# A change to a kernel

A Trainium2 kernel in Tile. Each change is traced through the code before it is run; then its result is given, and at the end why.

## The inputs

From the reference program:

~~~python
D_MODEL = 1024
BATCH = 1
SEQ = 1024
DEPTH = 1
DEC_BATCH = 8
DEC_SEQ = 8
PAST_LEN = 512
PAGE_SIZE = 128
N_BRANCH = 4
MIX_W = D_MODEL // 4
SB_HEADS = 4
SB_HD = MIX_W // SB_HEADS
SB_BLOCK = 128
SB_BIAS_INIT = -7.0
CONV_W = 3
RW_HD = 64
RW_HEADS = MIX_W // RW_HD
RW_DECAY_LORA = 32
RW_A_LORA = 32
RW_G_LORA = 64
RW_COLS = 3 * MIX_W + RW_DECAY_LORA + RW_A_LORA + RW_G_LORA
RW_GN_EPS = 64e-5
CHUNK = 128
SGU_GROUPS = 4
SGU_GD = MIX_W // SGU_GROUPS
N_MEM = 256
X_HEADS = 4
X_HD = D_MODEL // X_HEADS
D_FF = 4 * D_MODEL
ALPHA = (2 * DEPTH) ** 0.25
BETA = (8 * DEPTH) ** -0.25
LN_EPS = 1e-5
OFF_B = 3 * MIX_W
OFF_C = 6 * MIX_W
OFF_D = OFF_C + RW_COLS
IN_COLS = OFF_D + 2 * MIX_W
kernel_name = 'stickbreak_conv_rwkv7_sgu_hybrid_step'
~~~

The reference program's inputs, by name, type and shape:

~~~text
x_prompt: float32 [1, 1024, 1024]
x_sample: float32 [8, 8, 1024]
mem_prompt: float32 [1, 256, 1024]
cache_k: float32 [1, 40, 128, 4, 64]
cache_v: float32 [1, 40, 128, 4, 64]
page_table: int32 [8, 4]
cache_mem_k: float32 [1, 8, 256, 4, 256]
cache_mem_v: float32 [1, 8, 256, 4, 256]
state_conv: float32 [1, 8, 2, 256]
state_wkv: float32 [1, 8, 4, 64, 64]
state_shift: float32 [1, 8, 896]
w_in: float32 [1, 1024, 2944]
sb_bias: float32 [1, 4]
w_gate: float32 [1, 1024, 4096]
b_gate: float32 [1, 4096]
w_branch: float32 [1, 4, 256, 1024]
w_o: float32 [1, 1024, 1024]
conv_w: float32 [1, 3, 256]
rw_mu: float32 [1, 896]
rw_w0: float32 [1, 256]
rw_w2: float32 [1, 32, 256]
rw_a0: float32 [1, 256]
rw_a2: float32 [1, 32, 256]
rw_g2: float32 [1, 64, 256]
rw_kk: float32 [1, 256]
rw_ka: float32 [1, 256]
rw_rk: float32 [1, 4, 64]
rw_gn_g: float32 [1, 256]
rw_gn_b: float32 [1, 256]
sgu_ln_g: float32 [1, 256]
sgu_ln_b: float32 [1, 256]
sgu_ws: float32 [1, 4, 128, 128]
sgu_b: float32 [1, 4, 128]
w_mq: float32 [1, 1024, 1024]
w_mk: float32 [1, 1024, 1024]
w_mv: float32 [1, 1024, 1024]
w_mo: float32 [1, 1024, 1024]
w_up: float32 [1, 1024, 4096]
w_down: float32 [1, 4096, 1024]
ln1_g: float32 [1, 1024]
ln1_b: float32 [1, 1024]
ln2_g: float32 [1, 1024]
ln2_b: float32 [1, 1024]
ln3_g: float32 [1, 1024]
ln3_b: float32 [1, 1024]
~~~

## The kernel

This version passes the check below. Parts that the changes do not touch are left out, as marked.

~~~python
from contextlib import ExitStack
import numpy as np
import concourse.bass as bass
import concourse.tile as tile
from concourse import mybir
F32 = mybir.dt.float32
F32R = mybir.dt.float32r
I32 = mybir.dt.int32
AF = mybir.ActivationFunctionType
ALU = mybir.AluOpType
AX = mybir.AxisListType
PSUM = bass.MemoryType.PSUM
DRAM = bass.MemoryType.DRAM
T = 1088
NP = 1024
CH = ((0, 384), (384, 384), (768, 320))
DEC = float(np.exp(-0.5))
ALPHA = float(2.0 ** 0.25)
C_BG, C_CONV, C_MU, C_W0, C_A0, C_KK, C_KA, C_RK, C_GNG, C_GNB, C_SB = 0, 32, 38, 45, 47, 49, 51, 53, 55, 57, 59
NVEC = 63
CTEMPS = 7
ABUFS = 4
EARLY, LATE = (1, 3), (2, 0)
HR = (slice(0, 64), slice(64, 128))
def sv(a, x):
    return a.rearrange("p (s x) -> p s x", x=x)
MEM0, MEM1, MEM2 = 2, 0, 2
UNITS = dict(first=8, pre=1, blk=1, u1=1, u2=0, uw=0, chain=1, chain2=0, smp=1, norm=1, d0=1, d1=1, zp=1, zo=1, ysp=1, z=1, wt=0)
class Kern:
    def __init__(self, ctx, tc, I, O, dbg=None):
        self.ctx, self.tc, self.nc, self.I, self.O, self.dbg = ctx, tc, tc.nc, I, O, dbg
        self.wk2 = False
    def pool(self, name, bufs=1, **kw):
        if kw.get("space") is not DRAM:
            kw["reuse_waits"] = "tile"
        return self.tc.tile_pool(name=name, bufs=bufs, **kw)
    def g(self, name, shape=None, pool=None, dtype=F32):
        return (pool or self.gp).tile(shape or [128, 1152], dtype, name=name, tag="g")
    def mm_ps(self, name="mm"):
        self.mmi += 1
        return self.mmp[self.mmi % len(self.mmp)].tile([128, 512], F32, name=name, tag="mm")
    def wk_ps(self, name="wk", tag="wk"):
        return self.psw.tile([128, 512], F32, name=name, tag=tag, bufs=2 if tag == "wk" and self.wk2 else None)
    def act_tables(self, *after):
        ld = self.nc.scalar.preload_act_table_set("natural_log_exp_and_others")
        for a in after:
            self.tc.add_manual_dep(ld.ins, a.ins.name, mybir.DependencyInfo(mybir.DependencyClass.NoSync, mybir.DependencyReason.DATA),
                                   reason="the functions before it are in another set")
    def split_w(self, src, eng=None, pool=None):
# ... lines 50 to 52 left out
        else:
            self.wi += 1
            ph, pl = self.wp[self.wi % len(self.wp)]
        raw = self.wraw.tile([128, 1024], F32, name="wraw", tag="raw")
        nc.sync.dma_start(raw, src)
        hi = ph.tile([128, 1024], F32R, name="whi", tag="hi")
        lo = pl.tile([128, 1024], F32R, name="wlo", tag="lo")
        nc.scalar.copy(hi, raw)
        (eng or self.lo_eng).tensor_sub(lo, raw, hi.bitcast(F32))
        return hi, lo
    def gemm_b(self, ps, n, w, x, kts=8, first=True, last=True):
        nc = self.nc
        steps = []
        for kt in range(kts):
            (wh, wl), (xh, xl) = w(kt), x(kt)
            steps += [(wh, xh), (wh, xl), (wl, xh)]
        for i, (a, b) in enumerate(steps):
            nc.tensor.matmul(ps[:, :n], a, b, start=first and i == 0, stop=last and i == len(steps) - 1)
    def gemm_a(self, ps, n, t, act, w, kts=8):
        nc = self.nc
        steps = []
        for kt in range(kts):
            ah, al = act(kt, t)
            wh, wl = w(kt)
            steps += [(ah, wh), (ah, wl)] if t == 8 else [(ah, wh), (al, wh), (ah, wl)]
        for i, (a, b) in enumerate(steps):
            nc.tensor.matmul(ps[:, :n], a, b, start=i == 0, stop=i == len(steps) - 1)
    @staticmethod
    def chunk_act(hi, lo):
        def f(kt, t):
            c, o = (2, 256) if t == 8 else (t // 3, (t % 3) * 128)
            return hi[c][:, kt, o:o + 128], (None if t == 8 else lo[c][:, kt, o:o + 128])
        return f
    def split_act(self, ps, hi, lo, c, kt, off, n):
        nc = self.nc
        nc.scalar.copy(hi[c][:, kt, off:off + n], ps)
        nc.vector.tensor_sub(lo[c][:, kt, off:off + n], ps, hi[c][:, kt, off:off + n].bitcast(F32))
        e = off + n
        if c == 2 and e == 320:
            nc.vector.tensor_copy(hi[2][:, kt, 320:384], lo[2][:, kt, 256:320].bitcast(F32))
    def run(self):
        tc, nc, I, O = self.tc, self.nc, self.I, self.O
# ... lines 95 to 98 left out
        self.wraw = ctx.enter_context(self.pool("wraw", 2))
# ... lines 100 to 102 left out
        ident = self.ident = const.tile([128, 128], F32, name="ident")
        vec = self.vec = const.tile([128, NVEC], F32, name="vec")
        eps = self.eps = const.tile([128, 4], F32, name="eps")
# ... lines 106 to 113 left out
        self.hC = self.dr.tile([128, 7, 1097], F32, name="hC")
        self.hD = self.dr.tile([128, 9, 512], F32, name="hD")
        self.qk = self.dr.tile([4, 128, T], F32, name="qk")
        self.vA = self.dr.tile([2, 128, 1152], F32, name="vA")
        self.br = [self.dr.tile([2, 128, T], F32, name=f"br{i}") for i in range(4)]
        self.early = {i: self.dr.tile([8, 128, T], F32, name=f"gate{i}") for i in EARLY}
        self.mkv = self.dr.tile([2, 128, 2048], F32, name="mkv")
        self.bonus = self.dr.tile([128, 2, T], F32, name="bonus")
        self.x1d = self.dr.tile([9, 128, 1024], F32, name="x1d")
# ... lines 123 to 126 left out
        cc = s_c.enter_context(self.pool("cC", side="right"))
        self.psw = s_c.enter_context(self.pool("psc", 1, space=PSUM))
        self.psa = s_c.enter_context(self.pool("psa", 1, space=PSUM))
        self.wk2 = True
        self.h_c(cc)
        self.units = self.fillers()
        self.branch_c(cc)
        self.wk2 = False
        s_c.close()
        s_a = ExitStack()
# ... lines 137 to 139 left out
        self.psw = s_a.enter_context(self.pool("psA", 1, space=PSUM))
# ... lines 141 to 143 left out
        self.ab = s_a.enter_context(self.pool("aslots", ABUFS, side="right"))
# ... lines 145 to 154 left out
        self.psw = s_m.enter_context(self.pool("psg", 3, space=PSUM))
# ... lines 156 to 159 left out
        self.psw = ctx.enter_context(self.pool("psw2", 4, space=PSUM))
        self.rest(act, w)
    def fill(self, step):
        for _ in range(UNITS[step] if step else 1000):
            if next(self.units, None) is None:
                break
    def fillers(self):
# ... lines 167 to 170 left out
        with self.pool("early", 4) as ep:
# ... lines 172 to 176 left out
            for i in EARLY:
                for u in self.gate_early(ep, i):
                    yield u
                    k += 1
                    if k > MEM1 and k % MEM2 == 0 and next(mem, None):
                        yield 1
    def load_x(self, c):
        nc, I = self.nc, self.I
        n = CH[c][1]
        for k in range(8):
            rv = self.ct("xraw").rearrange("p r n -> p (r n)")[:, :n]
            nc.sync.dma_start(rv, I[f"x{c}"][:, k, :])
            nc.scalar.copy(self.xhi[c][:, k, :n], rv)
            nc.vector.tensor_sub(self.xlo[c][:, k, :n], rv, self.xhi[c][:, k, :n].bitcast(F32))
        if c == 2:
            nc.vector.tensor_copy(self.xhi[2][:, :, 320:384], self.xlo[2][:, :, 256:320].bitcast(F32))
    def h_tile(self, src, chunks=(0, 1, 2), w=None):
        hi, lo = w or self.split_w(src)
        for c in chunks:
            c0, n = CH[c]
            ps = self.mm_ps()
            self.gemm_b(ps, n, lambda kt: (hi[:, kt * 128:kt * 128 + 128], lo[:, kt * 128:kt * 128 + 128]),
                        lambda kt: (self.xhi[c][:, kt, :n], self.xlo[c][:, kt, :n]))
            yield c, c0, n, ps
    def h_a(self):
        nc, I, O = self.nc, self.I, self.O
        for m in range(4):
            st = self.g("stA", pool=self.db)
            for c, c0, n, ps in self.h_tile(I["w_in"][7 + m]):
                nc.scalar.copy(st[:, c0:c0 + n], ps[:, :n])
                if c < 2:
                    yield 1
            if m < 2:
                nc.gpsimd.dma_start(self.qk[m], st[:, :T])
            else:
                nc.gpsimd.dma_start(self.qk[m], st[:, :T])
                nc.gpsimd.dma_start(O["kT"][m - 2], st[:, :T])
            yield 1
        w = [self.split_w(I["w_v"][j]) for j in range(2)]
        wv = lambda kt: tuple(a[:, (kt % 4) * 256:(kt % 4) * 256 + 256] for a in w[kt // 4])
        st = [self.g("stv", [128, 9, 128], self.db) for _ in range(2)]
        for t in range(9):
# ... lines 219 to 228 left out
            if t < 8:
                yield 1
        for pr in range(2):
            nc.gpsimd.dma_start(self.vA[pr], st[pr].rearrange("p a b -> p (a b)"))
            nc.gpsimd.dma_start(O["v"][pr], st[pr].rearrange("p a b -> p (a b)"))
        yield 1
    def sb_chunk(self, ps, w, bias, carry, mask):
        nc = self.nc
        z, e = (self.ab.tile([128, 512], F32, name=x, tag=x) for x in ("z", "e"))
        nc.scalar.activation(z[:, :w], ps, AF.Identity, scale=0.125, bias=bias)
        nc.vector.tensor_scalar(e[:, :w], z[:, :w], 40.0, None, op0=ALU.min)
        if mask:
            mo, mw, m, neg = mask
            nc.gpsimd.tensor_add(z[:, mo:mo + mw], z[:, mo:mo + mw], neg)
        nc.scalar.activation(e[:, :w], e[:, :w], AF.Exp)
        nc.scalar.activation(e[:, :w], e[:, :w], AF.Ln, bias=self.eps[:, 2:3])
        nc.vector.tensor_max(e[:, :w], z[:, :w], e[:, :w])
        if mask:
            nc.vector.tensor_mul(e[:, mo:mo + mw], e[:, mo:mo + mw], m)
        rev = e[:, :w][:, ::-1]
        nc.vector.tensor_tensor_scan(rev, rev, rev, carry if carry is not None else 0.0, op0=ALU.add, op1=ALU.max)
        nc.vector.tensor_sub(z[:, :w], z[:, :w], e[:, :w])
        nc.scalar.activation(z[:, :w], z[:, :w], AF.Exp)
        return z, e
    def branch_a(self, ca):
        nc, I = self.nc, self.I
        am = ca.tile([128, 518], F32, name="am")
        nc.sync.dma_start(am, I["amask"])
        pt = ca.tile([128, 40], I32, name="pt")
        nc.sync.dma_start(pt, I["page_table"])
        ptf = ca.tile([128, 40], F32, name="ptf")
        nc.vector.tensor_copy(ptf, pt)
        nc.vector.tensor_scalar(ptf[:, 0:32], ptf[:, 0:32], 128.0, am[:, 512:513], op0=ALU.mult, op1=ALU.add)
        nc.vector.tensor_scalar(ptf[:, 32:40], ptf[:, 32:40], 32.0, am[:, 513:514], op0=ALU.mult, op1=ALU.add)
        rows = pt
        nc.vector.tensor_copy(rows, ptf)
        own = []
        for pr in range(2):
            qs = ca.tile([128, 64], F32, name="qs", tag="qs", bufs=2)
            nc.sync.dma_start(qs, self.qk[pr][:, NP:T])
            qb = ca.tile([128, 4, 4, 16], F32, name=f"qb{pr}")
# ... lines 270 to 273 left out
            kv = ca.tile([128, 192], F32, name=f"kv{pr}")
            nc.sync.dma_start(kv[:, 0:64], self.qk[2 + pr][:, NP:T])
            nc.sync.dma_start(kv[0:64, 64:192], self.vA[pr][0:64, NP:1152])
            qc = ca.tile([128, 8, 16], F32, name=f"qc{pr}")
            for par in range(2):
                nc.vector.tensor_copy(qc[:, par::2, :], qb[:, :, 3 * par, :])
            own.append((qb, kv, qc.rearrange("p s r -> p (s r)")))
        bias = ca.tile([128, 1], F32, name="sbb")
        nc.vector.tensor_mul(bias, self.vec[:, C_SB:C_SB + 1], am[:, 514:515])
        for h in range(1, 4):
            nc.vector.scalar_tensor_tensor(bias, self.vec[:, C_SB + h:C_SB + h + 1], am[:, 514 + h:515 + h], bias, op0=ALU.mult, op1=ALU.add)
        wP = ca.tile([128, 4, 8, 2, 16], F32, name="wP")
        for pr in range(2):
            if pr == 0:
                nc.gpsimd.memset(wP, 0.0)
            self.sample_a(pr, own, bias, am, rows, wP)
            kT, v = self.gp.tile([128, NP], F32, name="kT", tag="kT"), self.gp.tile([128, 8, 128], F32, name="v", tag="v")
            nc.sync.dma_start(kT, self.qk[2 + pr][:, 0:NP])
            nc.sync.dma_start(v.rearrange("p a b -> p (a b)"), self.vA[pr][:, 0:NP])
            for i4 in range(2):
                qT = self.gp.tile([128, 512], F32, name="qT", tag="qT")
                nc.sync.dma_start(qT, self.qk[pr][:, i4 * 512:i4 * 512 + 512])
                yo = self.ab.tile([128, 4, 128], F32, name="yo", tag="yo", bufs=1)
                for i in range(4 * i4, 4 * i4 + 4):
                    n = (i + 1) * 128
                    yps = self.wk_ps("yps", "y")
                    carry = [None, None]
                    for o in range(i // 4 * 512, -1, -512):
                        w = min(512, n - o)
                        zps = [self.psw.tile([128, 512], F32, name="z", tag="z", bufs=1) for _ in range(2)]
                        for hh in range(2):
                            nc.tensor.matmul(zps[hh][:, :w], qT[HR[hh], i % 4 * 128:i % 4 * 128 + 128], kT[HR[hh], o:o + w], start=True, stop=True)
                        for hh in range(2):
                            wt, S = self.sb_chunk(zps[hh][:, :w], w, self.vec[:, C_SB + 2 * pr + hh:C_SB + 2 * pr + hh + 1], carry[hh],
                                                  (i * 128 - o, 128, am[:, 0:128], am[:, 128:256]) if carry[hh] is None else None)
                            first, carry[hh] = carry[hh] is None, S[:, 0:1]
                            self.fill("z")
                            wT = self.ab.tile([128, 4, 128], F32, name="wT", tag="wT")
                            ps = self.transpose_sb([wt[:, j * 128:j * 128 + 128] for j in range(w // 128)])
                            nc.vector.tensor_copy(wT[:, :w // 128, :], ps[:, :w].rearrange("p (j q) -> p j q", q=128))
                            self.fill("wt")
                            for j in range(w // 128):
                                nc.tensor.matmul(yps[:, HR[hh]], wT[:, j, :], v[:, o // 128 + j, HR[hh]], start=first and hh == 0 and j == 0,
                                                 stop=o == 0 and hh == 1 and j == w // 128 - 1)
                    nc.vector.tensor_copy(yo[:, i % 4, :], yps[:, 0:128])
                yT = self.ab.tile([128, 512], F32, name="wT", tag="wT")
                nc.vector.tensor_copy(yT, self.transpose_sb([yo[:, j, :] for j in range(4)]))
                nc.gpsimd.dma_start(self.br[0][pr, :, i4 * 512:i4 * 512 + 512], yT)
    def transpose_sb(self, blocks):
        ps = self.psw.tile([128, 512], F32, name="wtp", tag="wtp", bufs=1)
        for j, b in enumerate(blocks):
            self.nc.tensor.transpose(ps[:b.shape[-1], j * 128:j * 128 + 128], b, self.ident)
        return ps
    def gather(self, t, src, rows, j):
        self.nc.gpsimd.indirect_dma_start(t, None, src, bass.IndirectOffsetOnAxis(ap=rows[:, j:j + 1], axis=0))
    def sample_a(self, s4, own, bias, am, rows, wP):
        nc, I = self.nc, self.I
        zp = self.psw.tile([128, 512], F32, name="zp", tag="d", bufs=1)
        q32 = lambda pr, s: own[pr][0][:, 2 * s4 + s // 2, 2 * (s % 2):2 * (s % 2) + 2, :].rearrange("p a b -> p (a b)")
        for p in range(2):
            for j in range(4):
                k2 = self.ab.tile([128, 512], F32, name="kp", tag="wT")
                for s in (2 * p, 2 * p + 1):
                    kp = k2[:, 256 * (s % 2):256 * (s % 2) + 256]
                    self.gather(kp, I["kpages"], rows, 16 * s4 + 4 * s + j)
                    for pr in range(2):
                        r = 64 * pr + 32 * p
                        nc.tensor.matmul(zp[r:r + 32, 128 * j:128 * j + 128], q32(pr, s), kp[:, 128 * pr:128 * pr + 128],
                                         start=s % 2 == 0, stop=s % 2 == 1)
                if j % 2:
                    self.fill("zp")
        zo = self.wk_ps("zo", "y")
        for pr in range(2):
            nc.tensor.matmul(zo[64 * pr:64 * pr + 64, 0:64], own[pr][2][:, 64 * s4:64 * s4 + 64], own[pr][1][:, 0:64], start=True, stop=True)
        m0 = 256 + 128 * s4
        wo, S = self.sb_chunk(zo[:, 0:64], 64, bias, None, (0, 64, am[:, m0:m0 + 64], am[:, m0 + 64:m0 + 128]))
        wp, _ = self.sb_chunk(zp, 512, bias, S[:, 0:1], None)
        self.fill("zo")
        ps = self.transpose_sb([wp[:, u::4] for u in range(4)])
        src = ps.rearrange("p (a s r) -> p a s r", s=2, r=16)
        dst = wP.rearrange("p u a s r -> p (u a) s r").rearrange("p (c t) s r -> p c (t s) r", t=2)
        for par in range(2):
            nc.vector.tensor_copy(dst[:, :, 3 * par, :], src[:, :, par, :])
        wTo = self.ab.tile([64, 128], F32, name="wTo", tag="yos", bufs=2)
        nc.vector.tensor_copy(wTo, self.transpose_sb([wo[:, 0:64]])[0:64, 0:128])
        y = self.psw.tile([128, 512], F32, name="ysp", tag="d", bufs=1)
        for pr in range(2):
            nc.tensor.matmul(y[64 * pr:64 * pr + 64, 0:128], wTo[:, 64 * pr:64 * pr + 64], own[pr][1][0:64, 64:192], start=True, stop=False)
        for s in range(4):
            vp = self.ab.tile([128, 4, 256], F32, name="vp", tag="vp", bufs=2)
            self.gather(vp.rearrange("p u f -> p (u f)"), I["vpages"], rows, 32 + 4 * s4 + s)
            self.fill("ysp")
            for u in range(4):
                for pr in range(2):
                    r = 64 * pr + 32 * (s // 2)
                    nc.tensor.matmul(y[r:r + 32, 0:128], wP[:, u, 4 * pr + s].rearrange("p a b -> p (a b)"), vp[:, u, 128 * pr:128 * pr + 128],
                                     start=False, stop=s % 2 == 1 and u == 3)
        ys = self.ab.tile([128, 128], F32, name="ys", tag="yos", bufs=2)
        nc.vector.tensor_copy(ys, y[:, 0:128])
        ps = self.transpose_sb([ys])
        yo = self.ab.tile([128, 64], F32, name="yos", tag="yos", bufs=2)
        for hh in range(2):
            nc.vector.tensor_copy(sv(yo[HR[hh]], 8), ps[HR[hh], 0:128].rearrange("p (s h q) -> p s h q", h=2, q=8)[:, :, hh, :])
        nc.gpsimd.dma_start(self.br[0][:, :, NP + 32 * s4:NP + 32 * s4 + 32].rearrange("r p n -> p r n"), yo.rearrange("p (r n) -> p r n", r=2))
    def branch_b(self):
        nc, I, O, db = self.nc, self.I, self.O, self.db
        for pr in range(2):
            col = lambda j: self.vec[:, C_CONV + 2 * j + pr:C_CONV + 2 * j + pr + 1]
            zp = self.g("zp", pool=db)
            smp = zp[:, 1026:1106].rearrange("p (s x) -> p s x", x=10)
            nc.vector.memset(zp[:, 0:2], 0.0)
            stc = self.sm.tile([128, 16], F32, name="stc", tag="stc")
            nc.sync.dma_start(stc, I["conv0"][pr])
            nc.vector.tensor_copy(smp[:, :, 0:2], stc.rearrange("p (s x) -> p s x", x=2))
            gc = self.g("gc", pool=db)
            for c, c0, n, ps in self.h_tile(I["w_in"][11 + 2 + pr]):
                nc.scalar.copy(gc[:, c0:c0 + n], ps[:, :n])
                yield 1
            for c, c0, n, ps in self.h_tile(I["w_in"][11 + 4 + pr]):
                m = min(n, NP - c0)
                nc.vector.tensor_mul(zp[:, 2 + c0:2 + c0 + m], gc[:, c0:c0 + m], ps[:, :m])
                if m < n:
                    nc.vector.tensor_mul(smp[:, :, 2:10], gc[:, NP:T].rearrange("p (s x) -> p s x", x=8),
                                         ps[:, m:n].rearrange("p (s x) -> p s x", x=8))
                yield 1
            cv = self.sm.tile([128, 9, 2], F32, name="cv", tag="cv")
            nc.vector.tensor_copy(cv[:, 0, :], zp[:, 1024:1026])
            nc.vector.tensor_copy(cv[:, 1:9, :], smp[:, :, 8:10])
            nc.gpsimd.dma_start(O["conv"][pr], cv.rearrange("p a b -> p (a b)"))
            y = self.g("yconv", pool=db)
            nc.vector.tensor_scalar(y[:, :1104], zp[:, 0:1104], col(0), None, op0=ALU.mult)
            for j in (1, 2):
                nc.vector.scalar_tensor_tensor(y[:, :1104], zp[:, j:j + 1104], col(j), y[:, :1104], op0=ALU.mult, op1=ALU.add)
            for c, c0, n, ps in self.h_tile(I["w_in"][11 + pr]):
                m = min(n, NP - c0)
# ... lines 409 to 413 left out
                if c < 2:
                    yield 1
            nc.gpsimd.dma_start(self.br[1][pr], gc[:, :T])
            yield 1
    def h_d(self):
        nc, I = self.nc, self.I
        for half in range(2):
            w = [self.split_w(I["w_d"][half * 2 + j]) for j in range(2)]
            wd = lambda kt: tuple(a[:, (kt % 4) * 256:(kt % 4) * 256 + 256] for a in w[kt // 4])
            for t0 in (0, 4, 8):
                st = self.g("stD", [128, 4, 256], self.db)
                nt = min(4, 9 - t0)
                for t in range(t0, t0 + nt):
# ... lines 427 to 431 left out
                    else:
                        nc.scalar.copy(d[0:64], ps[64:128, :256])
                        nc.vector.tensor_add(d[0:64], d[0:64], ps[0:64, :256])
                    yield 1
                P = 128 if t0 < 8 else 64
                nc.gpsimd.dma_start(self.hD[:P, t0:t0 + nt, half * 256:half * 256 + 256], st[:P, :nt])
    def branch_d(self, dp):
        nc, I, O = self.nc, self.I, self.O
        gb = dp.tile([128, 2, 256], F32, name="sgln")
        nc.sync.dma_start(gb.rearrange("p a b -> p (a b)"), I["sgu_ln"])
        sb = dp.tile([128, 8], F32, name="sgub")
        nc.sync.dma_start(sb, I["sgu_b"])
        ws = dp.tile([128, 4, 128], F32, name="ws")
        nc.sync.dma_start(ws.rearrange("p a b -> p (a b)"), I["sgu_ws"])
        w8 = dp.tile([64, 4, 64], F32, name="ws8")
        nc.sync.dma_start(w8.rearrange("p a b -> p (a b)"), I["sgu_ws8"])
        tm = dp.tile([128, 192], F32, name="tmask")
# ... lines 449 to 451 left out
        for t0, nt in ((0, 4), (4, 4), (8, 1)):
            P, w, b0 = (128, ws, 0) if t0 < 8 else (64, w8, 4)
            u, v = (dp.tile([128, 4, 256], F32, name=x, tag=x) for x in ("du", "dv"))
            last = []
            for hf, d in enumerate((u, v)):
                nc.sync.dma_start(d[:P, :nt], self.hD[:P, t0:t0 + nt, hf * 256:hf * 256 + 256])
                last.append(nc.scalar.activation(d[:P, :nt], d[:P, :nt], AF.Gelu_apprx_tanh))
            self.act_tables(*last)
            st, mv, rs = (dp.tile([128, 4, k], F32, name=x, tag=x) for x, k in (("dst", 6), ("dmv", 2), ("drs", 3)))
# ... lines 461 to 474 left out
            for g in range(4):
                e = slice(64 * g, 64 * g + 64)
                ps = self.psw.tile([128, 512], F32, name="dg", tag="d", bufs=1)
# ... lines 478 to 481 left out
            for pr in range(2):
                ps = self.psw.tile([128, 512], F32, name="dtr", tag="d", bufs=1)
# ... lines 484 to 486 left out
                yT = dp.tile([128, 512], F32, name="yTD", tag="yTD")
                nc.scalar.copy(yT[:, :n], ps[:, :n])
                nc.gpsimd.dma_start(self.br[3][pr, :, t0 * 128:t0 * 128 + n], yT[:, :n])
    def layer_norm(self, d, P, n, g, b):
        nc = self.nc
        ng = (n + 511) // 512
        st = self.sm.tile([128, 2, 6], F32, name="bn", tag="bn")
        for i in range(ng):
            nc.vector.bn_stats(st[:P, i, :], d[:, i * 512:min(n, i * 512 + 512)])
        mv = self.sm.tile([128, 2], F32, name="mv", tag="bnmv")
        nc.vector.bn_aggr(mv[:P], st[:P, :ng, :])
        rs = self.sm.tile([128, 3], F32, name="rs", tag="bnrs")
# ... lines 499 to 504 left out
    def ct(self, name, tag="t"):
        return self.tp.tile([128, 2, 264], F32, name=name, tag=tag, bufs=CTEMPS if tag == "t" else 4)
    def cf(self, name, n, tag="t"):
        return self.ct(name, tag).rearrange("p r n -> p (r n)")[:, :2 * n].rearrange("p (r n) -> p r n", n=n)
    def h_c(self, cc):
        nc, I, O = self.nc, self.I, self.O
        sh0 = cc.tile([128, 56], F32, name="sh0")
        shn = cc.tile([128, 7, 9], F32, name="shn")
        nc.sync.dma_start(sh0, I["shift0"])
        st, w = {}, {}
        def head(m):
            st[m] = t = self.g("stC", pool=self.db)
            nc.vector.memset(t[:, 0:1], 0.0)
            nc.vector.tensor_copy(sv(t[:, 1025:1097], 9)[:, :, 0:1], sh0[:, 8 * m:8 * m + 8].rearrange("p (s x) -> p s x", x=1))
        def part(m, chunks):
            smp = sv(st[m][:, 1025:1097], 9)
            for c, c0, n, ps in self.h_tile(None, chunks, w[m]):
                k = min(n, NP - c0)
                nc.scalar.copy(st[m][:, 1 + c0:1 + c0 + k], ps[:, :k])
                if k < n:
                    nc.scalar.copy(smp[:, :, 1:9], sv(ps[:, k:n], 8))
        def tail(m):
            nc.vector.tensor_copy(shn[:, m, 0:1], st[m][:, 1024:1025])
            nc.vector.tensor_copy(shn[:, m, 1:9].rearrange("p (s x) -> p s x", x=1), sv(st[m][:, 1025:1097], 9)[:, :, 8:9])
            nc.gpsimd.dma_start(self.hC[:, m], st[m][:, :1097])
# ... lines 530 to 545 left out
    def branch_c(self, cc):
        nc, I, O = self.nc, self.I, self.O
        vec = self.vec
        self.cc = cc
        cm = self.cm = cc.tile([128, 648], F32, name="cmask")
        self.lw = cc.tile([128, 256], F32, name="lw")
        self.smask = cc.tile([128, 320], F32, name="smask")
        self.omu = cc.tile([128, 7], F32, name="omu")
# ... lines 554 to 557 left out
        self.S = [cc.tile([128, 2, 2, 64], F32, name=f"S{i}") for i in range(2)]
# ... lines 559 to 561 left out
        TT = self.TT = cc.tile([128, 8, 128], F32, name="TT")
# ... lines 563 to 581 left out
        for hh in range(2):
            nc.gpsimd.dma_start(O["p_wkv"][HR[hh]], self.S[0][HR[hh], :, hh, :])
    def c_pre(self, c):
        nc, vec, cc = self.nc, self.vec, self.cc
        smp = c == 4
        n, x, o, w = (64, 8, 1025, 72) if smp else (256, 64, 256 * c, 257)
        ns = n // x
        V = lambda q, pr: vec[:, q + pr:q + pr + 1]
        flat = lambda a: a.rearrange("p r n -> p (r n)")
        by = lambda a: a.rearrange("p r (s x) -> p (r s) x", x=x)
        d = {"c": c, "n": n, "x": x, "ns": ns}
        def shifted(m, k, name, tag="t"):
            raw, xs = self.ct("raw"), self.cf(name, n, tag)
            nc.sync.dma_start(raw[:, :k, :w], self.hC[:, m:m + k, o:o + w])
            for i in range(k):
                mu, om = vec[:, C_MU + m + i:C_MU + m + i + 1], self.omu[:, m + i:m + i + 1]
                if smp:
                    cur, prev, out = sv(raw[:, i, 0:72], 9)[:, :, 1:9], sv(raw[:, i, 0:72], 9)[:, :, 0:8], sv(xs[:, i], 8)
                else:
                    cur, prev, out = raw[:, i, 1:n + 1], raw[:, i, 0:n], xs[:, i]
                nc.scalar.mul(out, prev, mu)
                nc.vector.scalar_tensor_tensor(out, cur, om, out, op0=ALU.mult, op1=ALU.add)
            return xs
        def headsum(a):
            ps = self.wk_ps("hs")
            nc.tensor.matmul(ps[:, :2 * n].rearrange("p (r n) -> p r n", n=n), self.bones, a, start=True, stop=True)
            return ps[:, :2 * n].rearrange("p (r n) -> p r n", n=n)
        xl = shifted(6, 1, "xl")[:, 0]
        tl = d["tl"] = cc.tile([128, 256], F32, name="tl", tag="tl", bufs=3)
# ... lines 611 to 614 left out
        for rows, dst, b in ((slice(0, 32), sg, C_W0), (slice(32, 64), a, C_A0)):
# ... lines 616 to 623 left out
        for pr in range(2):
            nc.vector.tensor_tensor_scan(sg[:, pr], self.smask[:, 256:320] if smp else self.smask[:, 0:256], sg[:, pr], 0.0, op0=ALU.mult, op1=ALU.add)
        Pp = flat(self.ct("Pp"))[:, :2 * ns * (x + 1)].rearrange("p (s x) -> p s x", x=x + 1)
        pc = d["pc"] = cc.tile([128, 2, 8], F32, name="pc", tag="pc", bufs=2)
# ... lines 628 to 645 left out
        for pr in range(2):
# ... lines 647 to 651 left out
        at, bh, kh, v = (self.cf(q, n, "v") for q in ("at", "bh", "kh", "v"))
        rt = flat(cc.tile([128, 2, 256], F32, name="rt", tag="rt", bufs=2))[:, :2 * n].rearrange("p (r n) -> p r n", n=n)
# ... lines 654 to 656 left out
        for pr in range(2):
# ... lines 658 to 662 left out
        for pr in range(2):
            nc.vector.scalar_tensor_tensor(r[:, pr], r[:, pr], V(C_RK, pr), k[:, pr], op0=ALU.mult, op1=ALU.mult)
        raw = self.ct("raw")
# ... lines 666 to 678 left out
        d.update(at=at, bh=bh, kh=kh, v=v, rt=rt)
        return d
    def rsqrt(self, s, r, out, eng=None):
        nc = self.nc
        eng = eng or nc.vector
        nc.scalar.activation(r, s, AF.Ln)
        nc.scalar.activation(r, r, AF.Exp, scale=-0.5)
        nc.vector.tensor_mul(s, s, r)
        eng.tensor_mul(out, out, r)
        nc.vector.tensor_mul(s, s, r)
        nc.vector.tensor_scalar(s, s, -0.5, 1.5, op0=ALU.mult, op1=ALU.add)
        nc.vector.tensor_mul(out, out, s)
    def c_blocks(self, d):
        nc, cm, cc = self.nc, self.cm, self.cc
        smp = d["c"] == 4
        nblk, nb = (1, 64) if smp else (2, 128)
        at, bh, kh, rt, v = (d[q] for q in ("at", "bh", "kh", "rt", "v"))
        tok = d["tok"] = cc.tile([128, 4, 3, 128], F32, name="tok", tag="tok", bufs=2)
        X = d["X"] = cc.tile([128, 4, 2, 2, 64], F32, name="X", tag="X", bufs=2)
        Y = d["Y"] = cc.tile([128, 2, 256], F32, name="Y", tag="Y", bufs=2)
        LM = cc.tile([128, 4, 2, 2, 128], F32, name="LM", tag="LM", bufs=2)
# ... lines 700 to 704 left out
        for pr in range(2):
            for b in range(nblk):
# ... lines 707 to 712 left out
                lm = cc.tile([128, 2, 2, 128], F32, name="lm", tag="lm", bufs=2)
                for hh in range(2):
                    g = self.psw.tile([128, 4, 128], F32, name="gr", tag="gr", bufs=2)
# ... lines 716 to 727 left out
    def c_solve(self, d):
        nc, cc, c = self.nc, self.cc, d["c"]
        L = d["L"]
        Ld = self.dr.tile([4, 8, 32, 32], F32, name="Ld", tag=f"Ld{c}")
        Li = cc.tile([128, 32, 32], F32, name="Li", tag="Li")
        Ti = cc.tile([128, 8, 32], F32, name="Ti", tag="Ti")
        tp = cc.tile([128, 8, 32], F32, name="tpr", tag="tpr")
# ... lines 735 to 747 left out
        Td = self.dr.tile([4, 8, 8, 4, 32], F32, name="Td", tag=f"Td{c}")
        nc.sync.dma_start(Td.rearrange("q i l e t -> e (q i) l t"), Ti)
        TT = self.TT
        for q in range(4):
            nc.sync.dma_start(TT[32 * q:32 * q + 32, :, 32 * q:32 * q + 32], Td[q].rearrange("i l e t -> (l e) i t"))
    def c_uw(self, d):
        nc, cc = self.nc, self.cc
        smp = d["c"] == 4
        nblk, nb = (1, 64) if smp else (2, 128)
        TT, X, L = self.TT, d["X"], d["L"]
        WT = d["WT"] = cc.tile([128, 2, 256], F32, name="WT", tag="WT")
        Xf = X.rearrange("p b h k f -> p (b h k f)")
        if not smp:
            p1 = []
            for pr in range(2):
                p1.append(self.wk_ps("u1"))
# ... lines 764 to 766 left out
            for pr in range(2):
                e1 = self.ct("e1").rearrange("p r n -> p (r n)")[:, 0:512].rearrange("p (h f) -> p h f", f=128)
                nc.scalar.copy(e1.rearrange("p h f -> p (h f)"), p1[pr])
                p2 = self.psw.tile([128, 512], F32, name="u2", tag="gr", bufs=2)
# ... lines 771 to 775 left out
        for pr in range(2):
            ps = self.wk_ps("uw")
# ... lines 778 to 786 left out
    def c_chain(self, d):
# ... lines 788 to 791 left out
        U = d["X"].rearrange("p (r b) h k i -> p b r h k i", b=2)
        flat = lambda a: a.rearrange("p h i -> p (h i)")
        S, S2 = self.S
        for hh in range(2):
            nc.vector.tensor_mul(S2[HR[hh], :, hh, :], S[HR[hh], :, hh, :], pc[HR[hh], :, 4:5].to_broadcast([64, 2, 64]))
        S, S2 = S2, S
        for kx in range(4):
            b, q, ts = kx // 2, HR[kx % 2], slice(64 * kx, 64 * kx + 64)
            SA = cc.tile([128, 2, 2, 64], F32, name="SA", tag="SA", bufs=2)
            st = self.psa.tile([128, 2, 512], F32, name="st", tag="st")
# ... lines 802 to 805 left out
            tmp = cc.tile([128, 2, 64], F32, name="tmpS", tag="tmpS")
# ... lines 807 to 826 left out
    def c_sample(self, d):
        nc, I, O, cm, cc = self.nc, self.I, self.O, self.cm, self.cc
        tok, Mrb, X, WT, rt, Y, pc = (d[q] for q in ("tok", "Mrb", "X", "WT", "rt", "Y", "pc"))
        for pr in range(2):
# ... lines 831 to 837 left out
            st = self.psa.tile([128, 2, 512], F32, name="sas", tag="st")
            snp = self.psw.tile([128, 512], F32, name="snp", tag="gr", bufs=2)
            SA = cc.tile([128, 128], F32, name="SAs", tag="SA", bufs=2)
            for hh in range(2):
                R = HR[hh]
# ... lines 843 to 858 left out
    def c_norm(self, d):
        nc, vec, cc, n = self.nc, self.vec, self.cc, d["n"]
        V = lambda q, pr: vec[:, q + pr:q + pr + 1]
        c0 = NP if d["c"] == 4 else 256 * d["c"]
        Y = d["Y"][:, :, :n]
        q, q2 = self.cf("gnq", n), self.cf("gnr", n)
        bo = cc.tile([128, 2, 256], F32, name="bor", tag="bor")[:, :, :n]
# ... lines 866 to 877 left out
        for pr in range(2):
# ... lines 879 to 882 left out
        for pr in range(2):
# ... lines 884 to 886 left out
    def mem_kv(self, mp):
        nc, I, O = self.nc, self.I, self.O
        mh, ml = [], []
        for j in range(2):
            raw = self.wraw.tile([128, 1024], F32, name="mraw", tag="raw")
            nc.sync.dma_start(raw, I["memT"][j])
            h = mp.tile([128, 4, 256], F32R, name=f"memh{j}")
            l = mp.tile([128, 4, 256], F32R, name=f"meml{j}")
# ... lines 895 to 900 left out
        for m in range(16):
# ... lines 902 to 904 left out
            st = mp.tile([128, 256], F32, name="mst", tag="mst", bufs=2)
# ... lines 906 to 909 left out
            else:
# ... lines 911 to 914 left out
                st = mp.tile([128, 256], F32, name="mst", tag="mst", bufs=2)
# ... lines 916 to 921 left out
    def load_br(self, pool, i):
        nc = self.nc
        bh = [self.g("bhi", pool=pool, dtype=F32R) for _ in range(2)]
        bl = [self.g("blo", pool=pool, dtype=F32R) for _ in range(2)]
        for c, (c0, n) in enumerate(CH):
            raw = self.wraw.tile([128, 1024], F32, name="braw", tag="raw")
            rv = raw[:, :2 * n].rearrange("p (k n) -> p k n", n=n)
            nc.sync.dma_start(rv, self.br[i][:, :, c0:c0 + n].rearrange("k p n -> p k n"))
            for k in range(2):
                nc.scalar.copy(bh[k][:, c0:c0 + n], rv[:, k, :])
                nc.vector.tensor_sub(bl[k][:, c0:c0 + n], rv[:, k, :], bh[k][:, c0:c0 + n].bitcast(F32))
        return bh, bl
    def gate_w(self, i, m):
        nc, I = self.nc, self.I
        w = self.split_w(I["w_gate"][8 * i + m])
        raw = self.wraw.tile([128, 1024], F32, name="pwr", tag="raw")[:, :256]
        nc.sync.dma_start(raw, I["w_br"][i, m])
        ph = self.pw.tile([128, 256], F32R, name="pwh", tag="pwh", bufs=2)
        pl = self.pw.tile([128, 256], F32R, name="pwl", tag="pwl", bufs=2)
        nc.scalar.copy(ph, raw)
        nc.vector.tensor_sub(pl, raw, ph.bitcast(F32))
        return w, (ph, pl)
    def gate_tile(self, i, m, br, pp_ps, sgp, early=False, w=None):
        nc, I = self.nc, self.I
        bh, bl = br
        (hi, lo), (ph, pl) = w or self.gate_w(i, m)
        for c, (c0, n) in enumerate(CH):
# ... lines 949 to 955 left out
            sg = sgp.tile([128, 384], F32, name="sg", tag="sg", bufs=2 if early else 3)
            b = 8 * i + m
            if early:
                r, d = sg[:, :n], sgp.tile([128, 384], F32, name="sd", tag="sd", bufs=2)[:, :n]
# ... lines 960 to 971 left out
    def gate_early(self, pool, i):
        w = self.gate_w(i, 0)
        br = self.load_br(pool, i)
        for m in range(8):
            for c, (cs, p) in enumerate(self.gate_tile(i, m, br, lambda: self.mm_ps("pp"), pool, True, None if m else w)):
                self.nc.sync.dma_start(self.early[i][m, :, cs], p)
                yield 1
    def gates(self, w3):
        nc, I, mp = self.nc, self.I, self.mp
# ... lines 981 to 983 left out
        def add(i, m):
            if i == LATE[0]:
                mix.append(self.g("mix", pool=self.xp))
                nc.sync.dma_start(mix[m][:, :T], self.early[EARLY[0]][m])
                ad = self.sp.tile([128, T], F32, name="add", tag="add", bufs=2)
                nc.sync.dma_start(ad, self.early[EARLY[1]][m])
                nc.gpsimd.tensor_add(mix[m][:, :T], mix[m][:, :T], ad)
            for cs, p in self.gate_tile(i, m, br, lambda: self.wk_ps("pp"), self.sp, w=None if i != LATE[0] or m else w):
                nc.gpsimd.tensor_add(mix[m][:, cs], mix[m][:, cs], p)
                yield
# ... lines 994 to 1013 left out
    def new_act(self):
        hi = [self.ap.tile([128, 8, 384], F32R, name=f"ah{c}") for c in range(3)]
        lo = [self.ap.tile([128, 8, 384 if c < 2 else 320], F32R, name=f"al{c}") for c in range(3)]
        return hi, lo
    def split_mix(self, mix, act, c):
        nc = self.nc
        hi, lo = act
        c0, n = CH[c]
        for m in range(8):
            src = mix[m][:, c0:c0 + n]
            nc.scalar.copy(hi[c][:, m, :n], src)
            nc.vector.tensor_sub(lo[c][:, m, :n], src, hi[c][:, m, :n].bitcast(F32))
            if c == 2:
                nc.vector.tensor_copy(hi[2][:, m, 320:384], lo[2][:, m, 256:320].bitcast(F32))
    def out_proj(self, act, wsrc, xsrc, lnw, spill=None, w0=None):
# ... lines 1029 to 1033 left out
        for half in range(2):
# ... lines 1035 to 1037 left out
            for t in range(9):
                P = 128 if t < 8 else 64
# ... lines 1040 to 1046 left out
                if t == 8:
                    ex = self.exp.tile([64, 512], F32, name="ex8", tag="ex8", bufs=1)
# ... lines 1049 to 1060 left out
    def norm_rows(self, d, P, g, b):
        nc = self.nc
        st = self.sm.tile([128, 2, 6], F32, name="bn", tag="bn")
        for i in range(2):
            nc.vector.bn_stats(st[:P, i, :], d[:, i * 512:i * 512 + 512])
        mv = self.sm.tile([128, 2], F32, name="mv", tag="bnmv")
        nc.vector.bn_aggr(mv[:P], st[:P])
        rs = self.sm.tile([128, 2], F32, name="rs", tag="bnrs")
# ... lines 1069 to 1076 left out
    def to_act(self, act, y, t):
        nc = self.nc
        hi, lo = act
        P = 128 if t < 8 else 64
# ... lines 1081 to 1092 left out
    def softmax(self, ps, name="pT"):
        nc, sm = self.nc, self.pm
        v = ps.rearrange("p (h k) -> p h k", k=256)
        mx = sm.tile([128, 2], F32, name="mx", tag="mx", bufs=2)
        nc.vector.tensor_reduce(mx, v, axis=AX.X, op=ALU.max)
        nc.vector.tensor_scalar(mx, mx, -0.0625, None, op0=ALU.mult)
        p = sm.tile([128, 2, 256], F32, name="p", tag="p", bufs=2)
        su = sm.tile([128, 2], F32, name="su", tag="su", bufs=2)
# ... lines 1101 to 1109 left out
        pT = sm.tile([128, 4, 128], F32, name=name, tag=name, bufs=2 if name == "pT" else 1)
        nc.scalar.copy(pT.rearrange("p a b -> p (a b)"), tp)
        return pT
    def sample_x(self, qs, split):
        nc, I, pm = self.nc, self.I, self.pm
        sel = pm.tile([64, 32], F32, name="sel")
        nc.sync.dma_start(sel, I["sel"])
        z = pm.tile([128, 512], F32, name="zs")
        def own(src, name):
            t = self.gp.tile([128, 4, 4, 64], F32R, name=name, tag="g")
            nc.vector.memset(t.rearrange("p a s x -> p (a s x)").bitcast(F32), 0.0)
            t4 = t.rearrange("p (a b) s x -> p a b s x", b=2)
            for s4 in range(4):
                v, c = src(s4), 8 * s4
                nc.scalar.copy(t4[:, :, :, s4, c:c + 8], v)
                nc.vector.tensor_sub(t4[:, :, :, s4, 32 + c:40 + c], v, t4[:, :, :, s4, c:c + 8].bitcast(F32))
            return t
        parts = [(s2, hp) for s2 in range(2) for hp in range(2)]
        for s2, hp in parts:
# ... lines 1129 to 1138 left out
            r, lo = slice(64 * s2 + 32 * hp, 64 * s2 + 32 * hp + 32), pm.tile([128, 512], F32, name="slo", tag="p", bufs=2)
# ... lines 1140 to 1142 left out
        for s2, hp in parts:
# ... lines 1144 to 1153 left out
            o = pm.tile([128, 512], F32, name="so", tag="p", bufs=2)
# ... lines 1155 to 1159 left out
    def rest(self, act, w):
        nc, I, O, ctx = self.nc, self.I, self.O, self.ctx
# ... lines 1162 to 1165 left out
        rows = lambda d: (lambda t: d[t * 128:min(T, t * 128 + 128)])
        s_mk = ExitStack()
        pm = self.pm = s_mk.enter_context(self.pool("mkv"))
        mk, mv = pm.tile([128, 8, 256], F32, name="mk"), pm.tile([128, 2, 1024], F32, name="mv")
# ... lines 1170 to 1173 left out
        at = self.new_act()
        qs = pm.tile([128, 8, 64], F32, name="qs")
# ... lines 1176 to 1185 left out
        def split(ps, n, c, o, ks):
            nc.scalar.copy(at[0][c][:, ks, o:o + n], ps)
            nc.vector.tensor_sub(at[1][c][:, ks, o:o + n], ps, at[0][c][:, ks, o:o + n].bitcast(F32))
# ... lines 1189 to 1209 left out
        for _ in sample:
# ... lines 1211 to 1216 left out
        def up(m, pool):
            h_, l_ = self.g("fh", pool=fp, dtype=F32R), self.g("fl", pool=pool, dtype=F32R)
            hi, lo = self.split_w(I["w_up"][m])
            for c, (c0, n) in enumerate(CH):
# ... lines 1221 to 1223 left out
                r = rp.tile([128, 384], F32, name="r", tag="r")
# ... lines 1225 to 1230 left out
        def down(ms, hl, last=None):
            w = [self.split_w(I["w_down"][m]) for m in ms]
            act = lambda kt, t: tuple(a[:, t * 128:t * 128 + 128] for a in hl[kt])
            for t in (range(9) if not last else (8, *range(8))):
                P = 128 if t < 8 else 64
                for half in range(2):
# ... lines 1237 to 1243 left out
                    if t == 8:
                        ex = self.exp.tile([64, 512], F32, name="ex8", tag="ex8", bufs=1)
# ... lines 1246 to 1254 left out
        gb = [self.ap.tile([128, 1024], F32, name=x, tag="ah0" if i else "al0") for i, x in enumerate(("lng", "lnb"))]
# ... lines 1256 to 1258 left out
def _ktiles(w, m):
    M = w.shape[1]
    return w.reshape(8, 128, M // m, m).transpose(2, 1, 0, 3)
def _consts():
# ... lines 1263 to 1278 left out
    am = np.zeros((128, 518), f)
# ... lines 1280 to 1282 left out
        own = (4 * h + s % 64 // 16 == t // 8) & (t % 8 < s % 8)
# ... lines 1284 to 1292 left out
    return {"sel": np.tile(np.eye(32, dtype=f), (2, 1)), "cmask": cm, "amask": am, "tmask": tm, "smask": np.tile(sm, (128, 1)), "teye": te.reshape(128, 8, 32), "ident": np.eye(128, dtype=f)}
def _prep(a):
# ... lines 1295 to 1319 left out
    d["page_table"] = np.concatenate([np.tile(pt.reshape(1, 32), (128, 1)), np.repeat(pt.T, 32, 0)], 1)
# ... lines 1321 to 1324 left out
    rep = lambda v: np.tile(v.reshape(1, -1), (128, 1))
# ... lines 1326 to 1339 left out
    sb[:64, 4:8] = np.tile(b[:8], (8, 1))
# ... lines 1341 to 1346 left out
_OUTS = {"y": (T, 1024), "kT": (2, 128, T), "v": (2, 128, 1152), "mkT": (128, 8, 256), "mv": (128, 2, 1024), "conv": (2, 128, 18),
# ... lines 1348 to 1366 left out
def _build(tc, ins, outs):
    with ExitStack() as ctx:
        Kern(ctx, tc, ins, outs).run()
def kernel(**inputs):
    import concourse.bacc as bacc
    from concourse.bass_utils import run_bass_kernel_spmd
    arrays = _prep({k: np.asarray(v) for k, v in inputs.items()})
    nc = bacc.Bacc("TRN2", target_bir_lowering=False, num_devices=1)
    ins = {k: nc.dram_tensor(f"in_{k}", v.shape, mybir.dt.from_np(v.dtype), kind="ExternalInput").ap() for k, v in arrays.items()}
    outs = {k: nc.dram_tensor(f"out_{k}", s, F32, kind="ExternalOutput").ap() for k, s in _OUTS.items()}
    with tile.TileContext(nc) as tc:
        _build(tc, ins, outs)
    r = run_bass_kernel_spmd(nc, [{f"in_{k}": v for k, v in arrays.items()}], core_ids=[0])
    return _post({k: r.results[0][f"out_{k}"] for k in _OUTS})
~~~

## The check

Each version is built for the chip and then run in the instruction-level simulator with its race detector on. The run must end, and the outputs must be finite and agree with the reference within bounds. A version can fail by a data race, a semaphore race, a deadlock, NaN or inf, wrong values, a read of memory that it has not written, or a refusal by the build. The simulator fills memory that was never written with NaN and refuses most reads of bytes that still belong to an earlier tile. Tile gives a tile its slot at its first write; tiles of one tag take their slots in the order in which the code first writes them, while other ready work may be reordered; a deadlock over slots is found when the kernel is built. The race detector takes semaphore waits and drains, with what follows from them, as order. Queue order serves between TensorE's matmuls and transposes, except in the row-tile case below; on another engine it does not order a compute instruction's write after an earlier compute instruction's read, whatever the distance. It also counts as data races, when nothing orders them, two engines on one PSUM bank and 32-partition quadrant, reads included; two matmuls from different row tiles of one tiling mode into one bank and quadrant; and two Pool instructions in which different Q7 cores both read or both write the same 16 partitions, the cores being counted from each operand's start partition. A wait on an engine's compute instruction covers its earlier compute instructions. Most reads of SBUF or PSUM bytes last written under another tensor's name are refused, padding included.

## Change 1, to the kernel above

~~~diff
--- before.py
+++ after.py
@@ -24,8 +24,9 @@
 HR = (slice(0, 64), slice(64, 128))
 def sv(a, x):
     return a.rearrange("p (s x) -> p s x", x=x)
+AHEAD = 1
 MEM0, MEM1, MEM2 = 2, 0, 2
-UNITS = dict(first=8, pre=1, blk=1, u1=1, u2=0, uw=0, chain=1, chain2=0, smp=1, norm=1, d0=1, d1=1, zp=1, zo=1, ysp=1, z=1, wt=0)
+UNITS = dict(first=8, pre=1, blk=1, u1=1, u2=0, uw=0, chain=1, chain2=0, smp=1, norm=1, d0=1, d1=1, z=1, wt=0)
 class Kern:
     def __init__(self, ctx, tc, I, O, dbg=None):
         self.ctx, self.tc, self.nc, self.I, self.O, self.dbg = ctx, tc, tc.nc, I, O, dbg
@@ -286,7 +287,7 @@
         for pr in range(2):
             if pr == 0:
                 nc.gpsimd.memset(wP, 0.0)
-            self.sample_a(pr, own, bias, am, rows, wP)
+            smp = self.sample_a(pr, own, bias, am, rows, wP)
             kT, v = self.gp.tile([128, NP], F32, name="kT", tag="kT"), self.gp.tile([128, 8, 128], F32, name="v", tag="v")
             nc.sync.dma_start(kT, self.qk[2 + pr][:, 0:NP])
             nc.sync.dma_start(v.rearrange("p a b -> p (a b)"), self.vA[pr][:, 0:NP])
@@ -308,6 +309,7 @@
                                                   (i * 128 - o, 128, am[:, 0:128], am[:, 128:256]) if carry[hh] is None else None)
                             first, carry[hh] = carry[hh] is None, S[:, 0:1]
                             self.fill("z")
+                            next(smp, None)
                             wT = self.ab.tile([128, 4, 128], F32, name="wT", tag="wT")
                             ps = self.transpose_sb([wt[:, j * 128:j * 128 + 128] for j in range(w // 128)])
                             nc.vector.tensor_copy(wT[:, :w // 128, :], ps[:, :w].rearrange("p (j q) -> p j q", q=128))
@@ -319,6 +321,8 @@
                 yT = self.ab.tile([128, 512], F32, name="wT", tag="wT")
                 nc.vector.tensor_copy(yT, self.transpose_sb([yo[:, j, :] for j in range(4)]))
                 nc.gpsimd.dma_start(self.br[0][pr, :, i4 * 512:i4 * 512 + 512], yT)
+            for _ in smp:
+                self.fill("z")
     def transpose_sb(self, blocks):
         ps = self.psw.tile([128, 512], F32, name="wtp", tag="wtp", bufs=1)
         for j, b in enumerate(blocks):
@@ -330,25 +334,30 @@
         nc, I = self.nc, self.I
         zp = self.psw.tile([128, 512], F32, name="zp", tag="d", bufs=1)
         q32 = lambda pr, s: own[pr][0][:, 2 * s4 + s // 2, 2 * (s % 2):2 * (s % 2) + 2, :].rearrange("p a b -> p (a b)")
+        def scores(p, j, kp):
+            for s in range(2):
+                for pr in range(2):
+                    r = 64 * pr + 32 * p
+                    nc.tensor.matmul(zp[r:r + 32, 128 * j:128 * j + 128], q32(pr, 2 * p + s), kp[:, s, 128 * pr:128 * pr + 128], start=s == 0, stop=s == 1)
+        ahead = []
         for p in range(2):
             for j in range(4):
-                k2 = self.ab.tile([128, 512], F32, name="kp", tag="wT")
-                for s in (2 * p, 2 * p + 1):
-                    kp = k2[:, 256 * (s % 2):256 * (s % 2) + 256]
-                    self.gather(kp, I["kpages"], rows, 16 * s4 + 4 * s + j)
-                    for pr in range(2):
-                        r = 64 * pr + 32 * p
-                        nc.tensor.matmul(zp[r:r + 32, 128 * j:128 * j + 128], q32(pr, s), kp[:, 128 * pr:128 * pr + 128],
-                                         start=s % 2 == 0, stop=s % 2 == 1)
-                if j % 2:
-                    self.fill("zp")
-        zo = self.wk_ps("zo", "y")
+                kp = self.ab.tile([128, 2, 256], F32, name="kp", tag="kp", bufs=2)
+                for s in range(2):
+                    self.gather(kp[:, s, :], I["kpages"], rows, 16 * s4 + 8 * p + 4 * s + j)
+                ahead.append((p, j, kp))
+                yield
+                if len(ahead) > AHEAD:
+                    scores(*ahead.pop(0))
+        while ahead:
+            scores(*ahead.pop(0))
+        zo = self.psw.tile([128, 512], F32, name="zo", tag="z", bufs=1)
         for pr in range(2):
             nc.tensor.matmul(zo[64 * pr:64 * pr + 64, 0:64], own[pr][2][:, 64 * s4:64 * s4 + 64], own[pr][1][:, 0:64], start=True, stop=True)
         m0 = 256 + 128 * s4
         wo, S = self.sb_chunk(zo[:, 0:64], 64, bias, None, (0, 64, am[:, m0:m0 + 64], am[:, m0 + 64:m0 + 128]))
         wp, _ = self.sb_chunk(zp, 512, bias, S[:, 0:1], None)
-        self.fill("zo")
+        yield
         ps = self.transpose_sb([wp[:, u::4] for u in range(4)])
         src = ps.rearrange("p (a s r) -> p a s r", s=2, r=16)
         dst = wP.rearrange("p u a s r -> p (u a) s r").rearrange("p (c t) s r -> p c (t s) r", t=2)
@@ -360,9 +369,9 @@
         for pr in range(2):
             nc.tensor.matmul(y[64 * pr:64 * pr + 64, 0:128], wTo[:, 64 * pr:64 * pr + 64], own[pr][1][0:64, 64:192], start=True, stop=False)
         for s in range(4):
-            vp = self.ab.tile([128, 4, 256], F32, name="vp", tag="vp", bufs=2)
+            vp = self.ab.tile([128, 4, 256], F32, name="vp", tag="vp", bufs=1)
             self.gather(vp.rearrange("p u f -> p (u f)"), I["vpages"], rows, 32 + 4 * s4 + s)
-            self.fill("ysp")
+            yield
             for u in range(4):
                 for pr in range(2):
                     r = 64 * pr + 32 * (s // 2)
~~~

### Trace

1. The hunks, in order.
 - `AHEAD = 1` is added; `UNITS` loses the keys `zp`, `zo`, `ysp`.
 - `smp = self.sample_a(...)` now only creates a generator.
 - `next(smp, None)` comes after `self.fill("z")` inside the `hh` loop, before the `wT` transpose.
 - `for _ in smp: self.fill("z")` drains the rest at the end of each `pr`.
 - In `sample_a`, `kp` leaves tag "wT" for tag "kp" (`bufs=2`, [128, 2, 256]), `scores` runs one item behind, and `yield` replaces the fills.
 - `zo` leaves PSUM tag "y" for PSUM tag "z" with `bufs=1`.
 - `vp` goes from `bufs=2` to `bufs=1`, with a `yield` after its gather.

2. Names and keys. The three removed fills were the only printed users of "zp", "zo" and "ysp", and all three became yields. The remaining printed calls in this branch use "z" and "wt", which exist. No KeyError appears.

3. Space. `kp` adds 2 × 512 × 4 = 4096 bytes per partition. `vp` gives back 1024 × 4 = 4096 bytes. The SBUF sum is unchanged. PSUM gains no tag, since "z" is already one bank of `psA`.

4. Gather indices. Before, the index was `16 * s4 + 4 * s + j` with s = 2p, 2p+1. Now it is `16 * s4 + 8 * p + 4 * s + j` with s = 0, 1. At p=1, s=1, j=3, s4=0 the old form gives 12 + 3 = 15 and the new 8 + 4 + 3 = 15. `q32(pr, 2 * p + s)` follows the same shift. The values agree.

5. Does the accumulation in `zp` survive the interleaving? `scores(p, j)` issues s=0 with start and s=1 with stop, without a yield between. Rows r are 0 or 32 for pr=0 and 64 or 96 for pr=1, so the two pairs occupy different quadrants. The Trainium skill (PSUM page) says that `first_mm` clears bits, not data, over the bank on the written quadrants; columns finished for an earlier j keep their data. Closed.

6. `kp` slots. With `AHEAD = 1`, call 1 gathers item 0, call 2 gathers item 1, and call 3 first runs `scores` of item 0 and then gathers item 2 into item 0's slot. At most two are alive with two slots. This tag does not block.

7. When does each part of the generator run? The loop has 8 yields, then one after the `wp` chunk, then four for `vp`: 13 in all. Calls to `next(smp)` occur once per (i, o, hh):
 - i=0, 1, 2, 3 each have only o=0, so two calls each: calls 1 to 8.
 - i=4 starts at o = 512: hh=0 is call 9, hh=1 is call 10; o=0 gives calls 11 and 12.
 - i=5, 6, 7 give four calls each, 24 in total.
 Call 8 stops at the eighth yield (p=1, j=3). Call 9 resumes there, runs both outstanding `scores`, and goes on to `zo`, its two `sb_chunk`s and the ninth yield. Call 9 falls at hh=0.

8. PSUM tag "z" at call 9. Before the `hh` loop, code order has already written `zps[0]` and `zps[1]`, both `tag="z", bufs=1`. They share one slot: `zps[1]` takes it after the only reader of `zps[0]`, the line `nc.scalar.activation(z[:, :w], ps, AF.Identity, ...)` of chunk hh=0. That works, because this reader needs nothing from `zps[1]`. The only reader of `zps[1]` is the same line in chunk hh=1, written after call 9. Tile gives slots of a tag in code order, so `zo` comes after `zps[1]`, and its first matmul needs that reader to have run.

9. Can the hh=1 chunk be moved ahead of `zo`? Its data is ready: `zps[1]` is written, and `carry[1]` is None at this o. But its Identity activation is the first write of a tile in the SBUF pool `self.ab`, tag "z". In code order the first writes of that tag around call 9 are:
 - k: chunk hh=0 of i=4
 - k+1: `wo`'s z, which reads `zo[:, 0:64]`
 - k+2: `wp`'s z, which reads `zp`
 - k+3: chunk hh=1, which reads `zps[1]`
 Tiles of one tag are first written in that order. `ABUFS = 4` gives free slots but does not change the order, so k+3 cannot come before k+1.

10. Is the cycle closed? The k+3 activation must follow the k+1 activation. The k+1 activation reads `zo`. The matmuls into `zo` need the single PSUM "z" slot, still held by `zps[1]`. `zps[1]` is released only after the k+3 activation. No edge depends on timing, on the engine's queue or on an omitted line. In the earlier version `zo` sat in "y" and the whole of `sample_a` was traced before any `zps`, so no open tile was behind it.

11. Would a call at hh=1 have avoided this? There both readers are already traced before the resume, so the slot would be free. The count in step 7 decides the matter: eight yields make the ninth call odd, and odd calls are hh=0. pr=1 makes a fresh generator and gives the same parity.

12. Remaining places. `y` takes tag "d" after `zp`, whose reader in the `wp` chunk is traced before. `transpose_sb` tiles of tag "wtp" are each read in the code before the next is written, the `wo` transpose included. The single `vp` slot is read by the matmuls after its yield, before the next gather. `wP` for pr=1 is rewritten after the last matmuls of pr=0, since the generator of pr=0 is finished first. Operands stay legal: the PSUM tiles are written by TensorE, and the gathers go to SBUF.

13. Weighing. Indices, accumulation bits, space and the other tags hold. The move of `zo` into the one-slot PSUM tag "z", reached between the hh=0 and hh=1 chunks, makes a circular wait together with the order of SBUF tag "z". It is certain on every schedule, and a deadlock over slots shows when the kernel is built, before any value is computed. The forecast is a deadlock at call 9, i=4, o=512, hh=0, pr=0.

Verdict before the run: it deadlocks (chance of passing: 5 in 100).

### Result

The version deadlocked.

~~~text
DeadlockException: Deadlock detected!
Tile vp_5924 (needed by I-5927, InstDMACopy from kernel.py::332) is waiting for a slot of tag 'vp' (without tag= or offset=, a tile's tag is its name) of pool 'aslots' (bufs=1); all of that tag's slots are held by vp_5839.
Tile qT_7392 (needed by I-7393, InstDMACopy from kernel.py::296) is waiting for a slot of tag 'qT' (without tag= or offset=, a tile's tag is its name) of pool 'gA' (bufs=2); all of that tag's slots are held by qT_5678, qT_6847.
Tile zo_5748 (needed by I-5749, InstMatmult from kernel.py::356) is waiting for a slot of tag 'z' of pool 'psA' (bufs=1); all of that tag's slots are held by z_5683.
Tile kp_7017 (needed by I-7020, InstDMACopy from kernel.py::332) is waiting for a slot of tag 'kp' (without tag= or offset=, a tile's tag is its name) of pool 'aslots' (bufs=2); all of that tag's slots are held by kp_6875, kp_6941.
Tile braw_9428 (needed by I-9429, InstDMACopy from kernel.py::938) is waiting for a slot of tag 'raw' of pool 'wraw' (bufs=2); all of that tag's slots are held by braw_9422, pwr_9412.
Tile mm_9517 (needed by I-9518, InstMatmult from kernel.py::71) is waiting for a slot of tag 'mm' (without tag= or offset=, a tile's tag is its name) of pool 'psd' (bufs=2); all of that tag's slots are held by mm_9445, mm_9481.
If the tiles on a line above must be live at the same time, raise bufs= for their tag or give some of them another tag.
  line 1386, in kernel: with tile.TileContext(nc) as tc:
~~~

## Trying a fix

Steps 8 to 10 found this: `zo_5748`, needed by I-5749, waits for the one slot of tag 'z' in pool 'psA', held by `z_5683`, which is `zps[1]`. A repair must give `zo` a slot whose earlier readers are already traced; 'wtp' is such a tag at every resume.

~~~diff
--- before.py
+++ after.py
@@ -352,5 +352,5 @@
         while ahead:
             scores(*ahead.pop(0))
-        zo = self.psw.tile([128, 512], F32, name="zo", tag="z", bufs=1)
+        zo = self.psw.tile([128, 512], F32, name="zo", tag="wtp", bufs=1)
         for pr in range(2):
             nc.tensor.matmul(zo[64 * pr:64 * pr + 64, 0:64], own[pr][2][:, 64 * s4:64 * s4 + 64], own[pr][1][:, 0:64], start=True, stop=True)
~~~

Every earlier "wtp" tile is copied out before a resume, and `zo` is read by the `wo` chunk before the next transpose, so the cycle is gone for both `pr`. No bank is added. SBUF tags "z" and "e" reach about three live tiles of four at call 9, and `vp` and `kp` are read before reuse. The remaining risk is a race or slot wait that the deadlock hid; it looks small. Chance of passing: 88 in 100.

The patched version passed the check.

The run confirms that `zo` in tag "wtp" removes the slot wait and that no fault hidden behind it fails the check; the patched version was not run on a chip. It cures the fault and keeps the whole interleaving. It gives up an overlap between `zo` and the transposes, which now share one slot. Tag "y" would also serve by the count, since `yps` of i=4 is not yet written at call 9; no run tested that. The "must" before the diff is too strict: by the same rule, an SBUF tag of its own for the `z` tiles of `sample_a`, if room is made for its slots, would let the hh=1 activation run ahead of `zo` and free the slot; no run tested that either.

## Why change 1 failed

The deciding rule is that tiles of one tag are first written in code order, free slots or not. The check states it; the message gives the held slot. Before the change, `sample_a` ran to its end before the `zps` of its own `pr`, and `zo` sat in "y", so `zo` never waited for a reader of a score tile that was traced later. The vp, kp, qT, raw and mm lines are likely work stuck behind the circle.

On a chip. The build stops while the instructions are being ordered, so no program exists and nothing reaches a chip.

The trace in hindsight. The forecast was right, by the real cause, and steps 7 to 10 decided it. The recount agrees: 13 yields and 24 calls per `pr` inside the `hh` loop, and 4096 bytes moved from `vp` to `kp`. One false clause stands in step 10: "the whole of `sample_a` was traced before any `zps`". That holds for pr=0 only; for pr=1 it followed all the `zps` of pr=0, whose readers were already traced, so its conclusion stands. The message confirms the pool, the tag and that a "z" tile holds the slot; it names neither hh nor the SBUF order, so those rest on the code. The patched version leaves call 9 at hh=0 and passes, so the resume point alone was not the fault; it needed the shared PSUM tag as well.

To carry over. When a generator that takes tiles from shared tags is resumed inside a loop, count its yields against the calls to find where each section lands. At that point, check whether a slot that the section needs is held by a tile whose reader is traced later and must itself take its turn behind the section in another tag.
